# A change to a kernel

A Trainium2 kernel in Tile for eight cores. Each change is traced through the code before it is run; then its result is given, and at the end why.

## The inputs

From the reference program:

~~~python
D_MODEL = 1024
BATCH = 1
SEQ = 256
DEPTH = 2
FOX_HEADS = 8
FOX_DIM = 64
DSA_HEADS = 8
DSA_DIM = 64
IDX_HEADS = 8
IDX_DIM = 32
DSA_MAX_TOPK = 256
RET_HEADS = 4
RET_QK_DIM = 64
RET_V_DIM = 128
RET_CHUNK = 128
Q_BLOCK = 128
FFN_HIDDEN = ((8 * D_MODEL + 3 * 256 - 1) // (3 * 256)) * 256
ROPE_THETA = 10000.0
NORM_EPS = 1e-6
FOX_W = FOX_HEADS * FOX_DIM
DSA_W = DSA_HEADS * DSA_DIM
RET_QK_W = RET_HEADS * RET_QK_DIM
RET_V_W = RET_HEADS * RET_V_DIM
N_BRANCH = 3
IN_SIZES = (FOX_W, FOX_W, FOX_W, FOX_HEADS,
            DSA_W, DSA_DIM, DSA_DIM, IDX_HEADS * IDX_DIM, IDX_DIM, IDX_HEADS,
            RET_QK_W, RET_QK_W, RET_V_W, RET_V_W,
            N_BRANCH * D_MODEL)
IN_COLS = sum(IN_SIZES)
kernel_name = 'hybrid_fox_dsa_retention_block'
_drawn_inputs = setup_float32
def setup_float32(seed: int = 0) -> dict:
    key = jax.random.key(0)
    ks = jax.random.split(key, 17)
    def nrm(k, shape, scale):
        return jax.random.normal(k, shape, jnp.float32) * scale
    res_scale = (2.0 * DEPTH) ** -0.5
    return {
        'x': nrm(ks[0], (BATCH, SEQ, D_MODEL), 1.0),
        'ln1_g': 1.0 + nrm(ks[1], (DEPTH, D_MODEL), 0.05),
        'w_in': nrm(ks[2], (DEPTH, D_MODEL, IN_COLS), D_MODEL ** -0.5),
        'fox_b_f': 3.0 + nrm(ks[3], (DEPTH, FOX_HEADS), 0.5),
        'fox_q_norm': 1.0 + nrm(ks[4], (DEPTH, FOX_DIM), 0.05),
        'fox_k_norm': 1.0 + nrm(ks[5], (DEPTH, FOX_DIM), 0.05),
        'dsa_q_norm': 1.0 + nrm(ks[6], (DEPTH, DSA_DIM), 0.05),
        'dsa_k_norm': 1.0 + nrm(ks[7], (DEPTH, DSA_DIM), 0.05),
        'ret_out_norm': 1.0 + nrm(ks[8], (DEPTH, RET_HEADS, RET_V_DIM), 0.05),
        'w_fox_out': nrm(ks[9], (DEPTH, FOX_W, D_MODEL), FOX_W ** -0.5),
        'w_dsa_out': nrm(ks[10], (DEPTH, DSA_W, D_MODEL), DSA_W ** -0.5),
        'w_ret_out': nrm(ks[11], (DEPTH, RET_V_W, D_MODEL), RET_V_W ** -0.5),
        'w_o': nrm(ks[12], (DEPTH, D_MODEL, D_MODEL), D_MODEL ** -0.5 * res_scale),
        'ln2_g': 1.0 + nrm(ks[13], (DEPTH, D_MODEL), 0.05),
        'w_ffn_in': nrm(ks[14], (DEPTH, D_MODEL, 2 * FFN_HIDDEN), D_MODEL ** -0.5),
        'w_ffn_out': nrm(ks[15], (DEPTH, FFN_HIDDEN, D_MODEL), FFN_HIDDEN ** -0.5 * res_scale),
    }
def setup_float32(seed=0):
    import zlib
    import numpy as np
    out = dict(_drawn_inputs(seed))
    spreads = {}
    factors = {'fox_q_norm': 8.0,
     'fox_k_norm': 8.0,
     'dsa_q_norm': 8.0,
     'dsa_k_norm': 8.0,
     'ret_out_norm': 4.727}
    for name, (base, spread) in spreads.items():
        noise = np.random.default_rng([zlib.crc32(name.encode()), seed]).standard_normal(out[name].shape)
        drawn = base * np.exp(spread * noise) if base else spread * noise
        out[name] = jnp.asarray(drawn.astype(out[name].dtype))
    for name, factor in factors.items():
        out[name] = (out[name] * factor).astype(out[name].dtype)
    return out
def setup_inputs():
    return {k: jnp.asarray(v).astype(jnp.bfloat16) for k, v in setup_float32(0).items()}
~~~

## The kernel

This version passes the check below. Parts that the changes do not touch are left out, as marked.

~~~python
import numpy as np
import concourse.bass as bass
from concourse import mybir
from contextlib import ExitStack
BF, F16, F32 = mybir.dt.bfloat16, mybir.dt.float16, mybir.dt.float32
AL = mybir.AluOpType
AF = mybir.ActivationFunctionType
AX = mybir.AxisListType
ET = mybir.EngineType
CORES = ("core_a", "core_b", "hbm")
NEG = -1.0e30
MARK = -3.0e38
EPS = 1e-6
# ... lines 14 to 31 left out
def _tables():
    import ml_dtypes
    f = np.float32
    def rope(half):
        inv = (f(10000.0) ** (-np.arange(half, dtype=f) / f(half))).astype(f)
        ang = np.arange(256, dtype=f)[:, None] * inv[None, :]
        c, s = np.cos(ang).astype(f), np.sin(ang).astype(f)
        return np.concatenate([c, c], 1), np.concatenate([-s, s], 1)
    c64, s64 = rope(32)
# ... lines 41 to 45 left out
    t1 = {"ident": np.eye(128, dtype=f), "c32": tok(c32), "s32": tok(s32), "hsel": np.concatenate([blk, blk], 1),
          "bmask": np.repeat(blk, 32, axis=1),
          "ep": (np.arange(128)[:, None] % 32 == np.arange(32)[None, :]).astype(f)}
# ... lines 49 to 51 left out
    t2 = {"c64": tok(c64), "s64": tok(s64), "negU": -np.concatenate([up, np.ones((128, 128), f)], 1)}
# ... lines 53 to 58 left out
    idb = np.eye(128, dtype=f).astype(ml_dtypes.bfloat16)
    tabb = np.concatenate([maskd, sel.reshape(128, 512)], 1).astype(ml_dtypes.bfloat16)
    pc1 = np.zeros((8, 128, 64), f)
    pc2 = np.zeros((8, 128, 256), f)
    pcb = np.zeros((8, 32, 256), f)
    logg = np.log1p(-(2.0 ** (-5.0 - np.arange(4))))
    for r in range(8):
# ... lines 66 to 70 left out
        pc2[r] = dt_.reshape(2, 128, 128).transpose(1, 0, 2).reshape(128, 256)
        rows = r * 32 + np.arange(32)
        pc1[r, :, 0:32] = np.tile(c32[rows].T, (4, 1))
        pc1[r, :, 32:64] = np.tile(s32[rows].T, (4, 1))
        pcb[r] = np.where(k[None, :] <= rows[:, None], 0.0, NEG)
    return tab1, off1, tab2, off2, idb, tabb, pc1, pc2, pcb.astype(ml_dtypes.bfloat16)
def kernel(tc, ins, outs):
# ... lines 78 to 80 left out
    V, A, P, T, S = nc.vector, nc.scalar, nc.gpsimd, nc.tensor, nc.sync
# ... lines 82 to 89 left out
    pid = nc.partition_id()
    with ExitStack() as es:
# ... lines 92 to 94 left out
        def ps(name, bank, dt=F32):
            return pp.tile([128, 512 if dt == F32 else 1024], dt, name=name, tag=f"bank{bank}")
        def sb(shape, dt, name):
            return pool.tile(shape, dt, name=name)
        def w_(shape, dt, name):
            two = name in ("us", "gs2", "tt", "gu", "gs", "m8")
            return wk.tile(shape, dt, name=name, tag=name, bufs=2 if two else 1)
        xin = sb([128, 2, 128], BF, "xin")
        idb = sb([128, 128], BF, "idb")
        gl = sb([128, 2, 2], BF, "gl")
        glf = sb([128, 2, 2], F32, "glf")
        glh = sb([128, 2, 2], F32, "glh")
# ... lines 107 to 109 left out
        pc1 = sb([128, 64], F32, "pc1")
        pc2 = sb([128, 256], F32, "pc2")
# ... lines 112 to 116 left out
        def C(k):
            if k in off1:
                o, n = off1[k]
                return ct1[:, o:o + n]
            o, n = off2[k]
            return ct2[:, o:o + n]
        ident = C("ident")
        mskb = ctb[:, 0:128]
        selb = ctb[0:32, 128:640].rearrange("p (j q) -> p j q", j=4)
        hp = pid // 2
        par = pid % 2
        W = []
        for l in range(2):
            W.append(dict(
                wr=ins["w_in"][l].rearrange("(k p) c -> p k c", p=128), fr=ins["w_ffn_in"][l].rearrange("(k p) c -> p k c", p=128),
                WI=sb([128, 8, 297], BF, f"WI{l}"), WA=sb([128, 8, 512], BF, f"WA{l}"), WB=sb([128, 8, 256], BF, f"WB{l}"),
                WG=sb([128, 8, 384], BF, f"WG{l}"), WF=sb([128, 8, 704], BF, "WF"), WO2=sb([128, 3, 1024], BF, "WO2"),
                WFo=sb([64, 8, 128], BF, f"WFo{l}"), WDo=sb([64, 8, 128], BF, f"WDo{l}"), WRo=sb([128, 4, 128], BF, f"WRo{l}"),
                WO=sb([128, 8, 128], BF, f"WO{l}")))
        WS = [sb([128, 8, 256], BF, f"WS{l}") for l in range(2)]
        def swap_wi(E, l):
            dst = WS[l][:].rearrange("p k (a h d) -> p k a h d", a=8, h=2)
            src = W[l]["WI"][:, :, 0:256].rearrange("p k (a h d) -> p k a h d", a=8, h=2)
            for k in range(8):
                E.tensor_copy(dst[:, k], src[:, k, :, ::-1, :])
        def load_wi(l):
            d = W[l]
            for h in range(2):
                S.dma_start(out=d["WI"][:, h * 4:h * 4 + 4, 0:296], in_=d["wr"][:, h * 4:h * 4 + 4, 2184:2480])
# ... lines 146 to 152 stand in the diff
        def load_g(l):
            d, wr = W[l], W[l]["wr"]
            for b in range(3):
                S.dma_start(out=d["WG"][:, :, b * 128:(b + 1) * 128], in_=wr[:, :, bass.ds(pid * 128 + (4016 + b * 1024), 128)])
# ... lines 157 to 160 left out
        def load_o(l):
            d = W[l]
            S.dma_start(out=d["WFo"][:], in_=ins["w_fox_out"][l].rearrange("(r p) c -> p r c", p=64))
            S.dma_start(out=d["WRo"][:], in_=ins["w_ret_out"][l].rearrange("(r p) c -> p r c", p=128))
            S.dma_start(out=d["WDo"][:], in_=ins["w_dsa_out"][l].rearrange("(r p) c -> p r c", p=64))
            S.dma_start(out=d["WO"][:], in_=ins["w_o"][l].rearrange("(r p) c -> p r c", p=128))
        def load_f(l):
            d, fr = W[l], W[l]["fr"]
            for h in range(2):
                for u in range(2):
                    S.dma_start(out=d["WF"][:, h * 4:h * 4 + 4, u * 352:u * 352 + 352], in_=fr[:, h * 4:h * 4 + 4, bass.ds(pid * 352 + u * 2816, 352)])
# ... lines 172 to 175 left out
        A.dma_start(out=gl[:, 0, :], in_=ins["ln1_g"].rearrange("l p -> p l"))
        A.dma_start(out=idb[:], in_=idb_d[:, :])
# ... lines 178 to 202 left out
        R = dict(
            hi=sb([128, 8, 256], F16, "r_hi"), lo=sb([128, 8, 256], F16, "r_lo"),
            s1=sb([128, 8, 2], F32, "r_s1"), mk=sb([32, 8, 256], BF, "r_mk"),
            yf=sb([64, 8, 256], F16, "r_yf"), yr=sb([128, 8, 128], F16, "r_yr"),
            yd=sb([64, 8, 256], F16, "r_yd"), m=sb([128, 8, 256], F16, "r_m"),
            h2=sb([128, 8, 256], F16, "r_h2"), s2=sb([128, 8, 2], F32, "r_s2"),
            a2=sb([128, 8, 256], F16, "r_a2"))
        r_out = sb([128, 2, 8, 128], BF, "r_out")
# ... lines 211 to 213 left out
        def xchg(dst, src, pat=None, rearr=None):
            sem = sems.pop(0)
            kw = dict(repeat=pat) if rearr is None else dict(rearrange=rearr)
            inc = cc.remote_dma_broadcast_einops(dst, src, remote_sem=sem, **kw)
            cc.wait_inc(sem, inc, acquire=[dst])
        AGP = "R p f -> S p R f"
        es.enter_context(tc.manual_schedule(engines={ET.PE, ET.Activation, ET.DVE, ET.Pool}))
        zb = sb([128, 512], BF, "zb")
        P.memset(zb[:], 0.0)
        onesc = sb([128, 1], F32, "onesc")
# ... lines 224 to 231 stand in the diff
        xT = sb([128, 256], F32, "xT0")
        qcol = sb([128, 2, 2], F32, "qcol")
        ronh = sb([128, 2, 128], F32, "ronh")
        bff = sb([128, 2], F32, "bff")
        ctr = [sb([128, 2, 2, 64], F32, f"ctr{l}") for l in range(2)]
        str_ = [sb([128, 2, 2, 64], F32, f"str{l}") for l in range(2)]
        warm(12)
        pt = ps("ps_x", 0, BF)
        for i in range(2):
            T.transpose(pt[:, i * 128:(i + 1) * 128], xin[:, i, :], idb[:])
        V.tensor_copy(glf[:, 0, :], gl[:, 0, :])
        V.tensor_copy(xT[:], pt[:, 0:256])
        A.activation(id16[:], idb[:], AF.Copy)
        def derive_rope(l):
            gsw = qk2[:, l].rearrange("p g (h d) -> p g h d", h=2)[:, :, ::-1, :]
            for i in range(2):
                cv = C("c64")[:, i * 64:(i + 1) * 64].unsqueeze(1).to_broadcast([128, 2, 64])
                P.tensor_tensor(ctr[l][:, i], cv, qk2[:, l], op=AL.mult)
                sv = C("s64")[:, i * 64:(i + 1) * 64].rearrange("p (h d) -> p h d", h=2)
# ... lines 251 to 260 left out
        def sums(x, s_dst):
# ... lines 262 to 269 left out
        def rstd_of(s_recv, nm):
            ms = w_([128, 2], F32, "rs_ms")
            V.tensor_reduce(ms[:], s_recv[:].rearrange("p r j -> p j r"), axis=AX.X, op=AL.add)
            var = w_([128, 2], F32, "rs_var")
            V.tensor_scalar(var[:], ms[:], 1.0 / 1024, EPS, op0=AL.mult, op1=AL.add)
            rstd = w_([128, 2], F32, "rstd" + nm)
            P.tensor_tensor(rstd[:], var[:], nhalf[:, 0:2], op=AL.pow)
            return rstd
        def bcast_of(rstd, nm):
            pb = ps("ps_bc", 2)
            for j in range(2):
                T.matmul(pb[:, j * 128:(j + 1) * 128], lhsT=rstd[:, j:j + 1].to_broadcast([128, 128]), rhs=ident, start=True, stop=True)
            rbc = w_([128, 256], F32, "rbc")
            A.activation(rbc[:], pb[:, 0:256], AF.Copy)
            return rbc
        class Soft:
# ... lines 286 to 292 left out
            def vmax(self, i):
                n = 128 * (i + 1)
                self.nmx[i] = w_([128, 1], F32, f"nm{self.nm}{i}")
                V.tensor_reduce(self.nmx[i][:], self.st[:, self.offs[i]:self.offs[i] + n], axis=AX.X, op=AL.max, negate=True)
            def exp(self, i):
                n = 128 * (i + 1)
                self.pe[i] = w_([128, 256], F16, f"pe{self.nm}{i}")
                self.rs[i] = w_([128, 1], F32, f"rs{self.nm}{i}")
                A.activation(self.pe[i][:, 0:n], self.st[:, self.offs[i]:self.offs[i] + n], AF.Exp, bias=self.nmx[i][:], accum_out=self.rs[i][:])
            def norm(self, i):
                n = 128 * (i + 1)
                ri = w_([128, 1], F32, f"ri{self.nm}{i}")
                V.reciprocal(ri[:], self.rs[i][:])
                self.pn[i] = w_([128, 256], F16, f"pn{self.nm}{i}")
                V.tensor_scalar(self.pn[i][:, 0:n], self.pe[i][:, 0:n], ri[:], None, op0=AL.mult)
            def trans(self, i):
                if i == 0:
                    self.ptp = ps("ptp" + self.nm, self.bk_pt, F16)
                for kt in range(i + 1):
                    b = i + kt
                    T.transpose(self.ptp[:, b * 128:(b + 1) * 128], self.pn[i][:, kt * 128:(kt + 1) * 128], id16[:])
            def cpt(self, i):
                A.activation(self.pt[:, i:2 * i + 1, :], self.ptp[:, i * 128:(2 * i + 1) * 128].rearrange("p (b q) -> p b q", q=128), AF.Copy)
            def pv(self, i):
                if i == 0:
                    self.yps = ps("yps" + self.nm, self.bk_y)
                for kt in range(i + 1):
                    T.matmul(self.yps[0:64, i * 128:(i + 1) * 128], lhsT=self.v16[:, kt, self.vo:self.vo + 64], rhs=self.pt[:, i + kt, :],
                             start=(kt == 0), stop=(kt == i))
            def cy(self, i):
                A.activation(self.y[:, i * 128:(i + 1) * 128], self.yps[0:64, i * 128:(i + 1) * 128], AF.Copy)
        hi_t = w_([128, 256], F16, "ns_hi")
        V.tensor_scalar(hi_t[:], xT[:], glf[:, 0, 0:1], None, op0=AL.mult)
        for l in range(2):
            w, r = W[l], R
            hi, lo = r["hi"], r["lo"]
            WI = w["WI"]
# ... lines 330 to 338 stand in the diff
                swap_wi(V, 0)
            V.tensor_copy(own[:, 0], hi[:, :, bass.ds(pid * 32, 32)])
            def idx_pass(q):
                h = (hi, lo)[q]
# ... lines 343 to 347 left out
                for g in range(2):
                    for k in range(8):
                        T.matmul(pQ[:, g * 32:(g + 1) * 32], lhsT=WI[:, k, g * 128:(g + 1) * 128], rhs=own[:, q, k, :],
                                 start=(st0 and g == 0 and k == 0), stop=False)
                    if g == 0:
                        for k in range(8):
                            T.matmul(pQ[0:32, 128:136], lhsT=own[:, q, k, :], rhs=WI[:, k, 288:296],
                                 start=False, stop=False)
                    for k in range(8):
                        T.matmul(pQ[:, 64 + g * 32:64 + (g + 1) * 32], lhsT=WS[l][:, k, g * 128:(g + 1) * 128], rhs=own[:, q, k, :],
                                 start=False, stop=(sp0 and g == 1 and k == 7))
            idx_pass(0)
            rstd = rstd_of(r["s1"], "a")
            ckr = w_([128, 2, 32], F32, "ckr")
            skr = w_([128, 2, 32], F32, "skr")
            rb32 = rstd[:].unsqueeze(2).to_broadcast([128, 2, 32])
            P.tensor_tensor(ckr[:], C("c32").rearrange("p (i d) -> p i d", i=2), rb32, op=AL.mult)
            P.tensor_tensor(skr[:], C("s32").rearrange("p (i d) -> p i d", i=2), rb32, op=AL.mult)
            V.tensor_copy(own[:, 1], lo[:, :, bass.ds(pid * 32, 32)])
            idx_pass(1)
            pKv = pK[:, 0:82].rearrange("p (i c) -> p i c", i=2)
            ka, kb = w_([128, 2, 32], F32, "ka"), w_([128, 2, 32], F32, "kb")
            qa, qb = w_([128, 2, 32], F32, "qa"), w_([128, 2, 32], F32, "qb")
# ... lines 371 to 428 stand in the diff
            wkb = w_([32, 256], F32, "wkb")
            cur, nxt = pC[0:32, 0:256], wka
            for it in range(8):
                m8 = w_([32, 8], F32, "m8")
                V.max(m8[:], cur if it == 0 else cur[:])
                V.match_replace(nxt[:], m8[:], cur if it == 0 else cur[:], MARK)
# ... lines 435 to 693 stand in the diff
                tt = w_([128, 256], F32, "tt")
                A.activation(tt[0:n], gs2[0:n], AF.Tanh, scale=0.5)
                V.tensor_tensor(us[0:n], pu[c][0:n, 256:512], rbc2[0:n], op=AL.mult)
# ... lines 697 to 735 stand in the diff
~~~

## The check

Each version is built for the chip and then run in the instruction-level simulator with its race detector on. The run must end, and the outputs must be finite and agree with the reference within bounds. A version can fail by a data race, a semaphore race, a deadlock, NaN or inf, wrong values, a read of memory that it has not written, or a refusal by the build. The simulator fills memory that was never written with NaN and refuses most reads of bytes that still belong to an earlier tile. Tile gives a tile its slot at its first write; tiles of one tag take their slots in the order in which the code first writes them, while other ready work may be reordered; a deadlock over slots is found when the kernel is built.

## Change 1, to the kernel above

~~~diff
--- before.py
+++ after.py
@@ -146,7 +146,7 @@
             S.dma_start(out=d["WI"][:, :, 296:297], in_=d["wr"][:, :, bass.ds(pid + 1536, 1)])
         def load_a(l):
             d, wr = W[l], W[l]["wr"]
-            for j, (base, idx, n) in enumerate([(0, pid, 64), (1544, pid, 64), (512, pid, 64), (2056, None, 64),
+            for j, (base, idx, n) in enumerate([(1544, pid, 64), (2056, None, 64), (0, pid, 64), (512, pid, 64),
                                                 (2480, hp, 64), (2736, hp, 64), (1024, pid, 64), (2120, None, 64)]):
                 src = wr[:, :, base:base + 64] if idx is None else wr[:, :, bass.ds(idx * n + base, n)]
                 S.dma_start(out=d["WA"][:, :, j * 64:(j + 1) * 64], in_=src)
@@ -224,8 +224,8 @@
         P.memset(onesc[:], 1.0)
         nhalf = sb([128, 8], F32, "nhalf")
         P.memset(nhalf[:], -0.5)
-        dum = ps("dum", 7)
         def warm(n, cols=512):
+            dum = ps("dum", 7)
             for _ in range(n):
                 T.matmul(dum[:, 0:cols], lhsT=zb[:, 0:128], rhs=zb[:, 0:cols], start=True, stop=True)
         id16 = sb([128, 128], F16, "id16")
@@ -330,9 +330,9 @@
             xchg(hi[:], hi_t[:], AGP)
             lo_t = w_([128, 256], F16, "ns_lo")
             V.scalar_tensor_tensor(lo_t[:], xT[:], glf[:, 0, l:l + 1], hi_t[:], op0=AL.mult, op1=AL.subtract)
+            xchg(lo[:], lo_t[:], AGP)
             sums(xT, r["s1"])
-            xchg(lo[:], lo_t[:], AGP)
-            warm(8)
+            warm(4)
             own = w_([128, 2, 8, 32], F16, "own")
             pK, pQ = ps("pK", 0), ps("pQ", 1)
             if l == 0:
@@ -371,58 +371,56 @@
             V.tensor_tensor(ka[:], pKv[:, :, 0:32], ckr[:], op=AL.mult)
             V.tensor_tensor(kb[:].rearrange("p i (h d) -> p i h d", h=2), pKv[:, :, 0:32].rearrange("p i (h d) -> p i h d", h=2)[:, :, ::-1, :],
                             skr[:].rearrange("p i (h d) -> p i h d", h=2), op=AL.mult)
-            V.tensor_tensor(qa[:], pQ[:, 0:64].rearrange("p (g q) -> p g q", g=2), pc1[:, 0:32].unsqueeze(1).to_broadcast([128, 2, 32]), op=AL.mult)
             ik4 = w_([128, 2, 4, 32], F32, "ik4")
             V.tensor_tensor(ik4[:], ka[:].unsqueeze(2).to_broadcast([128, 2, 4, 32]), kb[:].unsqueeze(2).to_broadcast([128, 2, 4, 32]), op=AL.add)
             iw = w_([32, 8], F32, "iw")
             A.activation(iw[:], pQ[0:32, 128:136], AF.Copy)
+            V.tensor_tensor(qa[:], pQ[:, 0:64].rearrange("p (g q) -> p g q", g=2), pc1[:, 0:32].unsqueeze(1).to_broadcast([128, 2, 32]), op=AL.mult)
             V.tensor_tensor(qb[:], pQ[:, 64:128].rearrange("p (g q) -> p g q", g=2), pc1[:, 32:64].unsqueeze(1).to_broadcast([128, 2, 32]), op=AL.mult)
-            pkt = ps("pkt", 2)
-            rbc_done = False
-            pA = [ps("pA0", 5), ps("pA1", 6)]
-            def a_hi(i, k):
-                T.matmul(pA[i][:, 0:512], lhsT=hi[:, k, i * 128:(i + 1) * 128], rhs=w["WA"][:, k, :], start=(k == 0), stop=False)
-            def a_lo(i, k):
-                T.matmul(pA[i][:, 0:256], lhsT=lo[:, k, i * 128:(i + 1) * 128], rhs=w["WA"][:, k, 0:256], start=False, stop=(k == 7))
-            if l == 0:
-                warm(2)
-            else:
-                for k in range(4):
-                    a_hi(0, k)
-            for i in range(2):
-                T.transpose(pkt[:, i * 128:(i + 1) * 128], ik4[:, i].rearrange("p a d -> p (a d)"), ident)
-            T.matmul(pkt[:, 256:264], lhsT=C("e")[0:32, :], rhs=iw[:], start=True, stop=True)
-            ikT = w_([128, 256], F32, "ikT")
-            A.activation(ikT[:], pkt[:, 0:256], AF.Copy)
             V.tensor_tensor(qa[:], qa[:], qb[:], op=AL.add)
             bd = w_([128, 2, 4, 32], F32, "bd")
             V.tensor_tensor(bd[:], qa[:].unsqueeze(2).to_broadcast([128, 2, 4, 32]),
                             C("bmask").rearrange("p (a q) -> p a q", a=4).unsqueeze(1).to_broadcast([128, 2, 4, 32]), op=AL.mult)
+            pkt = ps("pkt", 2)
+            for i in range(2):
+                T.transpose(pkt[:, i * 128:(i + 1) * 128], ik4[:, i].rearrange("p a d -> p (a d)"), ident)
+            ikT = w_([128, 256], F32, "ikT")
+            A.activation(ikT[:], pkt[:, 0:256], AF.Copy)
+            piw = ps("piw", 4)
+            T.matmul(piw[:, 0:8], lhsT=C("e")[0:32, :], rhs=iw[:], start=True, stop=True)
             iwt = w_([128, 2, 4], F32, "iwt")
-            V.tensor_tensor(iwt[:], pkt[:, 256:264].rearrange("p (g a) -> p g a", g=2), C("hsel").rearrange("p (g a) -> p g a", g=2), op=AL.mult)
+            V.tensor_tensor(iwt[:], piw[:, 0:8].rearrange("p (g a) -> p g a", g=2), C("hsel").rearrange("p (g a) -> p g a", g=2), op=AL.mult)
             iws = w_([128, 2], F32, "iws")
             V.tensor_reduce(iws[:], iwt[:], axis=AX.X, op=AL.add)
             epw = w_([128, 2, 32], F32, "epw")
             for g in range(2):
                 V.tensor_scalar(epw[:, g], C("ep"), iws[:, g:g + 1], None, op0=AL.mult)
-            if l == 0:
-                warm(2)
-            else:
-                for k in range(4, 8):
-                    a_hi(0, k)
-            pS = ps("pS", 3)
+            pAd = ps("pAd", 5)
+            def proj(bank, c0, n, i, h, k, start, stop):
+                T.matmul(bank, lhsT=(hi, lo)[h][:, k, i * 128:(i + 1) * 128], rhs=w["WA"][:, k, c0:c0 + n], start=start, stop=stop)
+            def qk_steps(bank, c0):
+                for i in range(2):
+                    for h in range(2):
+                        for k in range(8):
+                            proj(bank[:, i * 128:(i + 1) * 128], c0, 128, i, h, k, i == 0 and h == 0 and k == 0, i == 1 and h == 1 and k == 7)
+                            yield
+            dsteps = qk_steps(pAd, 0)
+            def fill(st, n):
+                for _ in range(n):
+                    if next(st, 1) == 1:
+                        return
+            if l == 1:
+                fill(dsteps, 6)
+            pS = [ps("pS0", 3), ps("pS1", 6)]
+            rel = [w_([128, 256], F32, f"rel{g}") for g in range(2)]
             for g in range(2):
-                T.matmul(pS[:, g * 256:(g + 1) * 256], lhsT=bd[:, g].rearrange("p a q -> p (a q)"), rhs=ikT[:], start=True, stop=True)
-            rel = [w_([128, 256], F32, f"rel{g}") for g in range(2)]
-            A.activation(rel[0][:], pS[:, 0:256], AF.Relu)
-            V.tensor_scalar(rel[1][:], pS[:, 256:512], 0.0, None, op0=AL.max)
+                T.matmul(pS[g][:, 0:256], lhsT=bd[:, g].rearrange("p a q -> p (a q)"), rhs=ikT[:], start=True, stop=True)
+            A.activation(rel[0][:], pS[0][:, 0:256], AF.Relu)
+            V.tensor_scalar(rel[1][:], pS[1][:, 0:256], 0.0, None, op0=AL.max)
             pC = ps("pC", 4)
             T.matmul(pC[0:32, 0:256], lhsT=idb[0:32, 0:32], rhs=pcb[:], start=True, stop=False)
-            if l == 0:
-                warm(1)
-            else:
-                for k in range(3):
-                    a_lo(0, k)
+            if l == 1:
+                fill(dsteps, 4)
             for g in range(2):
                 T.matmul(pC[0:32, 0:256], lhsT=epw[:, g], rhs=rel[g][:], start=False, stop=(g == 1))
             wka = w_([32, 256], F32, "wka")
@@ -435,259 +433,261 @@
                 cur, nxt = nxt, (wkb if nxt is wka else wka)
             mk = w_([32, 256], BF, "mk")
             V.tensor_scalar(mk[:], cur[:], MARK, NEG, op0=AL.not_equal, op1=AL.mult)
-            if l == 0:
+            fill(dsteps, 99)
+            pAf = ps("pAf", 6)
+            fill(qk_steps(pAf, 128), 99)
+            pArv = ps("pArv", 1)
+            for i in range(2):
                 for k in range(8):
-                    a_hi(0, k)
-                for k in range(3):
-                    a_lo(0, k)
-            for k in range(3, 8):
-                a_lo(0, k)
-            for k in range(8):
-                a_hi(1, k)
-            for k in range(8):
-                a_lo(1, k)
+                    proj(pArv[:, i * 256:(i + 1) * 256], 256, 256, i, 0, k, k == 0, k == 7)
             pBk = ps("pB", 0)
             if l == 0:
                 P.tensor_copy(bff[:], bf2[:, :, 0])
                 derive_rope(0)
                 derive_misc()
+            rj = [rstd[:, i:i + 1] for i in range(2)]
+            ss = [w_([128, 2, 2], F32, f"ss{f}") for f in range(2)]
+            fs = [w_([128, 2, 2], F32, f"fs{f}") for f in range(2)]
+            As = w_([128, 2, 384], F32, "As")
+            v16 = w_([128, 2, 128], F16, "v16")
+            qsq = w_([128, 64], F32, "qsq")
+            def nrm_sq(f, bank):
+                for i in range(2):
+                    for g in range(2):
+                        A.activation(qsq[:], bank[:, i * 128 + g * 64:i * 128 + (g + 1) * 64], AF.Square, scale=rj[i], accum_out=ss[f][:, i, g:g + 1])
+            def nrm_pow(f):
+                P.tensor_scalar(ss[f][:], ss[f][:], 1.0 / 64, EPS, op0=AL.mult, op1=AL.add)
+                P.tensor_tensor(ss[f][:], ss[f][:], nhalf[:, 0:4].rearrange("p (i g) -> p i g", i=2), op=AL.pow)
+                P.tensor_tensor(fs[f][:], ss[f][:], rstd[:].unsqueeze(2).to_broadcast([128, 2, 2]), op=AL.mult)
+            def nrm_scale(f, bank):
+                for i in range(2):
+                    for g in range(2):
+                        A.activation(As[:, i, f * 128 + g * 64:f * 128 + (g + 1) * 64], bank[:, i * 128 + g * 64:i * 128 + (g + 1) * 64], AF.Copy,
+                                     scale=fs[f][:, i, g:g + 1])
+            t1 = w_([128, 2, 2, 64], F32, "t1")
+            t2 = w_([128, 2, 2, 64], F32, "t2")
+            def rope(E, c0, ctab, stab):
+                v = As[:, :, c0:c0 + 128].rearrange("p i (a d) -> p i a d", a=2)
+                E.tensor_tensor(t1[:], v, ctab, op=AL.mult)
+                for i in range(2):
+                    E.tensor_tensor(t2[:, i].rearrange("p a (h d) -> p a h d", h=2), v[:, i].rearrange("p a (h d) -> p a h d", h=2)[:, :, ::-1, :],
+                                    stab(i), op=AL.mult)
+                E.tensor_tensor(v, t1[:], t2[:], op=AL.add)
+            nrm_sq(0, pAd)
+            nrm_pow(0)
             z = w_([128, 2], F32, "z")
             for i in range(2):
-                A.activation(z[:, i:i + 1], pKv[:, i, 40:41], AF.Identity, bias=bff[:, l:l + 1], scale=rstd[:, i:i + 1])
-            az, ez, lz, lf = (w_([128, 2], F32, n) for n in ("az", "ez", "lz", "lf"))
+                A.activation(z[:, i:i + 1], pKv[:, i, 40:41], AF.Identity, bias=bff[:, l:l + 1], scale=rj[i])
+            az, ez, lz, lf, e1, ey = (w_([128, 2], F32, n) for n in ("az", "ez", "lz", "lf", "e1", "ey"))
             A.activation(az[:], z[:], AF.Abs)
             A.activation(ez[:], az[:], AF.Exp, scale=-1.0)
-            A.activation(lz[:], ez[:], AF.Ln, bias=1.0)
+            P.tensor_scalar(lz[:], ez[:], 0.6931472, None, op0=AL.mult)
+            P.tensor_scalar(e1[:], ez[:], 1.0, None, op0=AL.add)
+            nrm_sq(1, pAf)
+            def newton():
+                A.activation(ey[:], lz[:], AF.Exp, scale=-1.0)
+                P.tensor_tensor(ey[:], ey[:], e1[:], op=AL.mult)
+                P.scalar_tensor_tensor(lz[:], ey[:], -1.0, lz[:], op0=AL.add, op1=AL.add)
+            nrm_scale(0, pAd)
+            nrm_pow(1)
+            newton()
+            rope(P, 0, ctr[l][:], lambda i: str_[l][:, i].rearrange("p a (h d) -> p a h d", h=2))
+            for i in range(2):
+                A.activation(As[:, i, 256:384], pArv[:, i * 256:i * 256 + 128], AF.Copy, scale=rj[i])
+            newton()
+            nrm_scale(1, pAf)
+            for i in range(2):
+                A.activation(v16[:, i, :], pArv[:, i * 256 + 128:i * 256 + 256], AF.Copy, scale=rj[i])
+            newton()
             P.tensor_scalar(lf[:], z[:], 0.0, None, op0=AL.min)
             P.tensor_tensor(lf[:], lf[:], lz[:], op=AL.subtract)
-            ss = w_([128, 2, 4], F32, "ss")
-            fs = w_([128, 2, 4], F32, "fs")
-            As = w_([128, 2, 384], F32, "As")
-            v16 = w_([128, 2, 128], F16, "v16")
-            rj = [rstd[:, i:i + 1] for i in range(2)]
-            qsq = w_([128, 2, 256], F32, "qsq")
-            def nrm_sq(i):
-                for g in range(4):
-                    A.activation(qsq[:, i, g * 64:(g + 1) * 64], pA[i][:, g * 64:(g + 1) * 64], AF.Square, scale=rj[i], accum_out=ss[:, i, g:g + 1])
-                P.tensor_scalar(ss[:, i, :], ss[:, i, :], 1.0 / 64, EPS, op0=AL.mult, op1=AL.add)
-                P.tensor_tensor(ss[:, i, :], ss[:, i, :], nhalf[:, 0:4], op=AL.pow)
-                P.tensor_scalar(fs[:, i, :], ss[:, i, :], rj[i], None, op0=AL.mult)
-            def nrm_scale(i):
-                for g in (1, 3, 0, 2):
-                    A.activation(As[:, i, g * 64:(g + 1) * 64], pA[i][:, g * 64:(g + 1) * 64], AF.Copy, scale=fs[:, i, g:g + 1])
-            dv_ = As[:, :, 0:256].rearrange("p i (a b d) -> p i a b d", a=2, b=2)[:, :, :, 1, :]
-            rv_ = As[:, :, 256:384].rearrange("p i (a d) -> p i a d", a=2)
-            t1 = w_([128, 2, 2, 64], F32, "t1")
-            t2 = w_([128, 2, 2, 64], F32, "t2")
-            def rope_d(E, i):
-                E.tensor_tensor(t1[:, i], dv_[:, i], ctr[l][:, i], op=AL.mult)
-                E.tensor_tensor(t2[:, i].rearrange("p a (h d) -> p a h d", h=2), dv_[:, i].rearrange("p a (h d) -> p a h d", h=2)[:, :, ::-1, :],
-                                str_[l][:, i].rearrange("p a (h d) -> p a h d", h=2), op=AL.mult)
-                E.tensor_tensor(dv_[:, i], t1[:, i], t2[:, i], op=AL.add)
-            u1 = w_([128, 2, 2, 64], F32, "u1")
-            u2 = w_([128, 2, 2, 64], F32, "u2")
-            def rope_r(E, i):
-                E.tensor_tensor(u1[:, i], rv_[:, i], C("c64")[:, i * 64:(i + 1) * 64].unsqueeze(1).to_broadcast([128, 2, 64]), op=AL.mult)
-                E.tensor_tensor(u2[:, i].rearrange("p a (h d) -> p a h d", h=2), rv_[:, i].rearrange("p a (h d) -> p a h d", h=2)[:, :, ::-1, :],
-                                C("s64")[:, i * 64:(i + 1) * 64].rearrange("p (h d) -> p h d", h=2).unsqueeze(1).to_broadcast([128, 2, 2, 32]), op=AL.mult)
-                E.tensor_tensor(rv_[:, i], u1[:, i], u2[:, i], op=AL.add)
-            def ev(i):
-                A.activation(As[:, i, 256:384], pA[i][:, 256:384], AF.Copy, scale=rj[i])
-                A.activation(v16[:, i, :], pA[i][:, 384:512], AF.Copy, scale=rj[i])
-            nrm_sq(0)
-            ev(0)
-            nrm_sq(1)
-            nrm_scale(0)
-            ev(1)
             for h in range(2):
                 for i in range(2):
                     for k in range(8):
                         T.matmul(pBk[:, h * 256 + i * 128:h * 256 + (i + 1) * 128], lhsT=hi[:, k, i * 128:(i + 1) * 128],
                                  rhs=w["WB"][:, k, h * 128:(h + 1) * 128], start=(k == 0), stop=(k == 7))
-            rbc = bcast_of(rstd, "a")
+            pTd = ps("pTd", 3)
+            qkd = w_([64, 512], F32, "qkd")
+            for i in range(2):
+                for a in range(2):
+                    T.transpose(pTd[0:64, a * 256 + i * 128:a * 256 + (i + 1) * 128], As[:, i, a * 64:(a + 1) * 64], ident)
+            A.activation(qkd[:, 0:256], pTd[0:64, 0:256], AF.Copy, scale=0.125)
+            A.activation(qkd[:, 256:512], pTd[0:64, 256:512], AF.Copy)
+            pTf = ps("pTf", 4)
+            qkf = w_([64, 512], F32, "qkf")
+            for i in range(2):
+                for a in range(2):
+                    T.transpose(pTf[0:64, a * 256 + i * 128:a * 256 + (i + 1) * 128], As[:, i, 128 + a * 64:128 + (a + 1) * 64], ident)
+            for a in range(2):
+                A.activation(qkf[:, a * 256:(a + 1) * 256], pTf[0:64, a * 256:(a + 1) * 256], AF.Copy, scale=qcol[0:64, l, a:a + 1])
+            negU = C("negU")
+            sD, sF = ps("sD", 5), ps("sF", 6)
+            for i in range(2):
+                n, o = 128 * (i + 1), 128 * i
+                T.matmul(sD[:, o:o + n], lhsT=qkd[:, i * 128:(i + 1) * 128], rhs=qkd[:, 256:256 + n], start=(i == 0), stop=False)
+                T.matmul(sD[:, o + i * 128:o + n], lhsT=idb[:], rhs=mskb, start=False, stop=False)
+            for i in range(2):
+                n, o = 128 * (i + 1), 128 * i
+                T.matmul(sF[:, o:o + n], lhsT=lf[:, 0:1].to_broadcast([128, 128]), rhs=negU[:, 0:n], start=(i == 0), stop=False)
+                if i == 1:
+                    T.matmul(sF[:, o + 128:o + 256], lhsT=lf[:, 1:2].to_broadcast([128, 128]), rhs=negU[:, 0:128], start=False, stop=False)
+                T.matmul(sF[:, o + i * 128:o + n], lhsT=idb[:], rhs=mskb, start=False, stop=False)
+                T.matmul(sF[:, o:o + n], lhsT=qkf[:, i * 128:(i + 1) * 128], rhs=qkf[:, 256:256 + n], start=False, stop=(i == 1))
             rv16 = w_([128, 2, 128], F16, "rv16")
             for i in range(2):
                 A.activation(rv16[:, i, :], pBk[:, i * 128:(i + 1) * 128], AF.Copy, scale=rj[i])
+            rope(P, 256, C("c64").rearrange("p (i d) -> p i d", i=2).unsqueeze(2).to_broadcast([128, 2, 2, 64]),
+                 lambda i: C("s64")[:, i * 64:(i + 1) * 64].rearrange("p (h d) -> p h d", h=2).unsqueeze(1).to_broadcast([128, 2, 2, 32]))
             ro = w_([128, 1], F32, "ro")
             P.tensor_copy(ro[:], rstd[:, bass.ds(par, 1)])
             zg = w_([128, 128], F32, "zg")
             A.activation(zg[:], pBk[:, bass.ds(par * 128 + 256, 128)], AF.Copy, scale=ro[:])
             tg = w_([128, 128], F32, "tg")
             A.activation(tg[:], zg[:], AF.Tanh, scale=0.5)
-            rope_d(P, 0)
-            nrm_scale(1)
-            pG = [ps("pG01", 1), ps("pG2", 2)]
-            for b in range(3):
-                for k in range(8):
-                    T.matmul(pG[b // 2][:, (b % 2) * 256:(b % 2) * 256 + 256], lhsT=w["WG"][:, k, b * 128:(b + 1) * 128], rhs=hi[:, k, :], start=(k == 0), stop=(k == 7))
             xchg(r["mk"][:], mk[:], AGP)
-            rope_r(P, 0)
-            rope_d(V, 1)
-            rope_r(V, 1)
             sg = w_([128, 128], F32, "sg")
             P.tensor_tensor(zg[:], zg[:], ronh[:, l], op=AL.mult)
             P.tensor_tensor(sg[:], tg[:], zg[:], op=AL.mult)
             P.tensor_tensor(sg[:], sg[:], zg[:], op=AL.add)
-            pT = ps("pT", 3)
-            prT = ps("prT", 4)
-            qkT = w_([128, 2, 256], F32, "qkT")
-            negU = C("negU")
-            pTv = pT[:, 0:512].rearrange("p (a q) -> p a q", a=2)
-            for i in range(2):
-                for a in range(2):
-                    T.transpose(pT[:, a * 256 + i * 128:a * 256 + (i + 1) * 128], As[:, i, a * 128:(a + 1) * 128], ident)
-                if i == 0:
-                    for a in range(2):
-                        A.activation(qkT[:, a, 0:128], pT[:, a * 256:a * 256 + 128], AF.Copy, scale=qcol[:, l, a:a + 1])
-            for a in range(2):
-                A.activation(qkT[:, a, 128:256], pT[:, a * 256 + 128:a * 256 + 256], AF.Copy, scale=qcol[:, l, a:a + 1])
-            qT, kT = qkT[:, 0], qkT[:, 1]
+            prT = ps("prT", 7)
             for i in range(2):
                 for a in range(2):
                     T.transpose(prT[0:64, a * 256 + i * 128:a * 256 + (i + 1) * 128], As[:, i, 256 + a * 64:320 + a * 64], ident)
+            rbc = bcast_of(rstd, "a")
             rqT = w_([64, 128], F16, "rqT")
             rkT = w_([64, 256], F16, "rkT")
+            fx = Soft("f", sF, 4, 0, 0, v16)
+            ds_ = Soft("d", sD, 3, 6, 64, v16)
+            fx.vmax(0)
+            fx.vmax(1)
+            fx.exp(0)
             A.activation(rqT[:], prT[0:64, bass.ds(par * 128, 128)], AF.Copy)
             A.activation(rkT[:], prT[0:64, 256:512], AF.Copy)
-            sF, sD = ps("sF", 5), ps("sD", 6)
-            for i in range(2):
-                n = 128 * (i + 1)
-                o = 128 * i
-                T.matmul(sF[:, o:o + n], lhsT=lf[:, 0:1].to_broadcast([128, 128]), rhs=negU[:, 0:n], start=(i == 0), stop=False)
-                if i == 1:
-                    T.matmul(sF[:, o + 128:o + 256], lhsT=lf[:, 1:2].to_broadcast([128, 128]), rhs=negU[:, 0:128], start=False, stop=False)
-                T.matmul(sF[:, o + i * 128:o + n], lhsT=idb[:], rhs=mskb, start=False, stop=False)
-            for i in range(2):
-                n = 128 * (i + 1)
-                o = 128 * i
-                T.matmul(sD[:, o:o + n], lhsT=qT[64:128, i * 128:(i + 1) * 128], rhs=kT[64:128, 0:n], start=(i == 0), stop=False)
-                T.matmul(sD[:, o + i * 128:o + n], lhsT=idb[:], rhs=mskb, start=False, stop=False)
-            for i in range(2):
-                n = 128 * (i + 1)
-                o = 128 * i
-                T.matmul(sF[:, o:o + n], lhsT=qT[0:64, i * 128:(i + 1) * 128], rhs=kT[0:64, 0:n], start=False, stop=(i == 1))
-            pAT = ps("pAT", 3)
+            fx.exp(1)
+            pAT = ps("pAT", 7)
             for k in range(2):
                 T.matmul(pAT[:, k * 128:(k + 1) * 128], lhsT=rkT[:, k * 128:(k + 1) * 128], rhs=rqT[:], start=True, stop=True)
-            fx = Soft("f", sF, 4, 0, 0, v16)
-            ds_ = Soft("d", sD, 2, 1, 64, v16)
+            fx.norm(0)
+            at = w_([128, 2, 128], F16, "at")
+            V.tensor_tensor(at[:], pAT[:, 0:256].rearrange("p (k q) -> p k q", k=2), pc2[:].rearrange("p (k q) -> p k q", k=2), op=AL.mult)
             th = w_([128, 3, 256], F32, "th")
+            pG = [ps("pG01", 1), ps("pG2", 2)]
+            def gate_mm(b):
+                for k in range(8):
+                    T.matmul(pG[b // 2][:, (b % 2) * 256:(b % 2) * 256 + 256], lhsT=w["WG"][:, k, b * 128:(b + 1) * 128], rhs=hi[:, k, :], start=(k == 0), stop=(k == 7))
             def gate(b):
                 gs = w_([128, 256], F32, "gs")
                 V.tensor_tensor(gs[:], pG[b // 2][:, (b % 2) * 256:(b % 2) * 256 + 256], rbc[:], op=AL.mult)
                 A.activation(th[:, b, :], gs[:], AF.Tanh, scale=0.5)
-            gate(0)
-            gate(1)
-            gate(2)
-            fx.vmax(0)
-            fx.vmax(1)
-            at = w_([128, 2, 128], F16, "at")
-            V.tensor_tensor(at[:], pAT[:, 0:256].rearrange("p (k q) -> p k q", k=2), pc2[:].rearrange("p (k q) -> p k q", k=2), op=AL.mult)
-            fx.exp(0)
-            fx.exp(1)
-            for i in range(2):
-                n = 128 * (i + 1)
-                o = 128 * i
+            gate_mm(0)
+            for i in range(2):
+                n, o = 128 * (i + 1), 128 * i
                 for j in range(4):
                     T.matmul(sD[:, o:o + n], lhsT=selb[:, j, :], rhs=r["mk"][:, i * 4 + j, 0:n], start=False, stop=(i == 1 and j == 3))
-            pO = ps("pO", 3)
+            fx.norm(1)
+            ds_.vmax(0)
+            ds_.exp(0)
+            ds_.vmax(1)
+            ds_.exp(1)
+            fx.trans(0)
+            fx.trans(1)
+            pO = ps("pO", 7)
             for k in range(2):
                 T.matmul(pO[:, 256:384], lhsT=at[:, k, :], rhs=rv16[:, k, :], start=(k == 0), stop=(k == 1))
-            ds_.vmax(0)
-            fx.norm(0)
-            ds_.vmax(1)
-            ds_.exp(0)
-            fx.norm(1)
-            ds_.exp(1)
+            gate_mm(1)
             osq = w_([128, 128], F32, "osq")
             oss = w_([128, 1], F32, "oss")
             A.activation(osq[:], pO[:, 256:384], AF.Square, accum_out=oss[:])
-            fx.trans(0)
-            fx.trans(1)
-            fx.cpt(0)
             ds_.norm(0)
             ds_.norm(1)
+            V.tensor_scalar(oss[:], oss[:], 1.0 / 128, EPS, op0=AL.mult, op1=AL.add)
+            orr = w_([128, 1], F32, "orr")
+            P.tensor_tensor(orr[:], oss[:], nhalf[:, 0:1], op=AL.pow)
+            yr = w_([128, 128], F16, "yr")
+            V.scalar_tensor_tensor(yr[:], pO[:, 256:384], orr[:], sg[:], op0=AL.mult, op1=AL.mult)
+            fx.cpt(0)
+            fx.cpt(1)
             ds_.trans(0)
             ds_.trans(1)
+            fx.pv(0)
+            fx.pv(1)
             ds_.cpt(0)
             ds_.cpt(1)
             ds_.pv(0)
             ds_.pv(1)
+            fx.cy(0)
+            fx.cy(1)
             ds_.cy(0)
             ds_.cy(1)
-            V.tensor_scalar(oss[:], oss[:], 1.0 / 128, EPS, op0=AL.mult, op1=AL.add)
-            orr = w_([128, 1], F32, "orr")
-            P.tensor_tensor(orr[:], oss[:], nhalf[:, 0:1], op=AL.pow)
+            xchg(r["yf"][:], fx.y[:], AGP)
             xchg(r["yd"][:], ds_.y[:], AGP)
-            yr = w_([128, 128], F16, "yr")
-            V.scalar_tensor_tensor(yr[:], pO[:, 256:384], orr[:], sg[:], op0=AL.mult, op1=AL.mult)
-            pyr = ps("pyr", 3, F16)
+            pyr = ps("pyr", 5, F16)
             T.transpose(pyr[:, 0:128], yr[:], id16[:])
             yrT = w_([128, 128], F16, "yrT")
             A.activation(yrT[:], pyr[:, 0:128], AF.Copy)
             xchg(r["yr"][:], yrT[:], AGP)
-            fx.cpt(1)
-            fx.pv(0)
-            fx.pv(1)
-            fx.cy(0)
-            fx.cy(1)
-            xchg(r["yf"][:], fx.y[:], AGP)
-            warm(10)
-            pd = ps("pd", 6)
+            gate_mm(2)
+            gate(0)
+            gate(1)
+            gate(2)
+            warm(3)
+            pf = ps("pf", 4)
+            for k in range(8):
+                T.matmul(pf[:, 0:256], lhsT=w["WFo"][:, k, :], rhs=r["yf"][:, k, :], start=(k == 0), stop=(k == 7))
+            mf = w_([128, 256], F32, "mf")
+            V.scalar_tensor_tensor(mf[:], th[:, 0, :], 1.0, pf[:, 0:256], op0=AL.add, op1=AL.mult)
+            pd = ps("pd", 3)
             for k in range(8):
                 T.matmul(pd[:, 0:256], lhsT=w["WDo"][:, k, :], rhs=r["yd"][:, k, :], start=(k == 0), stop=(k == 7))
             md = w_([128, 256], F32, "md")
             V.scalar_tensor_tensor(md[:], th[:, 1, :], 1.0, pd[:, 0:256], op0=AL.add, op1=AL.mult)
-            pr = ps("pr", 3)
-            for k in range(4):
-                T.matmul(pr[:, 0:256], lhsT=w["WRo"][:, k, :], rhs=r["yr"][:, 2 * k:2 * k + 2, :].rearrange("p a q -> p (a q)"), start=(k == 0), stop=(k == 3))
+            V.tensor_tensor(md[:], md[:], mf[:], op=AL.add)
             mr = w_([128, 256], F32, "mr")
-            V.scalar_tensor_tensor(mr[:], th[:, 2, :], 1.0, pr[:, 0:256], op0=AL.add, op1=AL.mult)
-            V.tensor_tensor(md[:], md[:], mr[:], op=AL.add)
-            mf = w_([128, 256], F32, "mf")
             mg = w_([128, 256], F16, "mg")
-            pf = ps("pf", 4)
+            pr = [ps("pr0", 0), ps("pr1", 6)]
+            for i in range(2):
+                c = slice(i * 128, (i + 1) * 128)
+                for k in range(4):
+                    T.matmul(pr[i][:, 0:128], lhsT=w["WRo"][:, k, :], rhs=r["yr"][:, 2 * k + i, :], start=(k == 0), stop=(k == 3))
+                V.scalar_tensor_tensor(mr[:, c], th[:, 2, c], 1.0, pr[i][:, 0:128], op0=AL.add, op1=AL.mult)
+                V.tensor_tensor(mg[:, c], md[:, c], mr[:, c], op=AL.add)
+            xchg(r["m"][:], mg[:], AGP)
+            warm(6)
+            h2_t = w_([128, 256], F16, "ns_hi")
+            x1 = sb([128, 256], F32, f"x1_{l}")
+            po = [ps("po0", 3), ps("po1", 5)]
             for i in range(2):
                 c = slice(i * 128, (i + 1) * 128)
                 for k in range(8):
-                    T.matmul(pf[:, c], lhsT=w["WFo"][:, k, :], rhs=r["yf"][:, k, c], start=(k == 0), stop=(k == 7))
-                V.scalar_tensor_tensor(mf[:, c], th[:, 0, c], 1.0, pf[:, c], op0=AL.add, op1=AL.mult)
-                V.tensor_tensor(mg[:, c], md[:, c], mf[:, c], op=AL.add)
-            xchg(r["m"][:], mg[:], AGP)
+                    T.matmul(po[i][:, 0:128], lhsT=w["WO"][:, k, :], rhs=r["m"][:, k, c], start=(k == 0), stop=(k == 7))
+                V.scalar_tensor_tensor(x1[:, c], po[i][:, 0:128], 0.5, xT[:, c], op0=AL.mult, op1=AL.add)
+                V.tensor_scalar(h2_t[:, c], x1[:, c], glf[:, 1, l:l + 1], None, op0=AL.mult)
+            xchg(r["h2"][:], h2_t[:], AGP)
+            sums(x1, r["s2"])
+            warm(5)
             xg = w_([128, 256], F32, "xg")
-            P.tensor_scalar(xg[:], xT[:], glf[:, 1, l:l + 1], None, op0=AL.mult)
-            warm(10)
-            h2_t = w_([128, 256], F16, "ns_hi")
-            po = ps("po", 0)
-            for i in range(2):
-                c = slice(i * 128, (i + 1) * 128)
+            hh = w_([128, 3, 256], F16, "hh")
+            pu = [ps(f"pu{c}", (0, 1, 6)[c]) for c in range(3)]
+            def up_mm(c, q):
+                n = 128 if c < 2 else 96
                 for k in range(8):
-                    T.matmul(po[:, c], lhsT=w["WO"][:, k, :], rhs=r["m"][:, k, c], start=(k == 0), stop=(k == 7))
-                V.scalar_tensor_tensor(h2_t[:, c], po[:, c], glh[:, 1, l:l + 1], xg[:, c], op0=AL.mult, op1=AL.add)
-            xchg(r["h2"][:], h2_t[:], AGP)
-            x1 = sb([128, 256], F32, f"x1_{l}")
-            V.scalar_tensor_tensor(x1[:], po[:, 0:256], 0.5, xT[:], op0=AL.mult, op1=AL.add)
-            sums(x1, r["s2"])
+                    T.matmul(pu[c][0:n, q * 256:(q + 1) * 256], lhsT=w["WF"][:, k, q * 352 + c * 128:q * 352 + c * 128 + n], rhs=r["h2"][:, k, :],
+                             start=(k == 0), stop=(k == 7))
+            up_mm(0, 0)
+            rstd2 = rstd_of(r["s2"], "b")
+            up_mm(0, 1)
+            rbc2 = bcast_of(rstd2, "b")
             if l == 0:
                 P.tensor_scalar(xg[:], x1[:], glf[:, 0, 1:2], None, op0=AL.mult)
                 derive_rope(1)
                 swap_wi(P, 1)
-            warm(8)
-            hh = w_([128, 3, 256], F16, "hh")
-            rbc2 = None
-            pu = [ps(f"pu{c}", (3, 1, 6)[c]) for c in range(3)]
+            a2s = w_([128, 8, 256], F16, "a2s")
+            pj = [ps(f"pj{b}", (3, 4, 5, 0)[b]) for b in range(4)]
             for c in range(3):
                 n = 128 if c < 2 else 96
-                for q, base in ((0, 0), (1, 352)):
-                    for k in range(8):
-                        T.matmul(pu[c][0:n, q * 256:(q + 1) * 256], lhsT=w["WF"][:, k, base + c * 128:base + c * 128 + n], rhs=r["h2"][:, k, :],
-                                 start=(k == 0), stop=(k == 7))
-                    if rbc2 is None:
-                        rstd2 = rstd_of(r["s2"], "b")
-                    elif c == 0:
-                        pass
-                if c == 0:
-                    rbc2 = bcast_of(rstd2, "b")
+                if c:
+                    up_mm(c, 0)
+                    up_mm(c, 1)
                 us = w_([128, 256], F32, "us")
                 gs2 = w_([128, 256], F32, "gs2")
                 V.tensor_tensor(gs2[0:n], pu[c][0:n, 0:256], rbc2[0:n], op=AL.mult)
@@ -697,39 +697,45 @@
                 gu = w_([128, 256], F32, "gu")
                 V.tensor_tensor(gu[0:n], gs2[0:n], us[0:n], op=AL.mult)
                 V.scalar_tensor_tensor(hh[0:n, c, :], tt[0:n], 1.0, gu[0:n], op0=AL.add, op1=AL.mult)
-            a2s = w_([128, 8, 256], F16, "a2s")
-            pj = [ps(f"pj{b}", (0, 2, 4, 5)[b]) for b in range(4)]
+            for c in range(3):
+                n = 128 if c < 2 else 96
+                for b in range(4):
+                    for jj in range(2):
+                        j = 2 * b + jj
+                        T.matmul(pj[b][:, jj * 256:jj * 256 + 256], lhsT=w["WO2"][0:n, c, j * 128:(j + 1) * 128], rhs=hh[0:n, c, :],
+                                 start=(c == 0 and jj == 0), stop=(c == 2 and jj == 1))
             for b in range(4):
-                for jj in range(2):
-                    j = 2 * b + jj
-                    for c in range(3):
-                        n = 128 if c < 2 else 96
-                        T.matmul(pj[b][:, jj * 256:jj * 256 + 256], lhsT=w["WO2"][0:n, c, j * 128:(j + 1) * 128], rhs=hh[0:n, c, :], start=(c == 0), stop=(c == 2))
-                    if jj:
-                        A.activation(a2s[:, j, :], pj[b][:, jj * 256:jj * 256 + 256], AF.Copy)
-                    else:
-                        V.tensor_copy(a2s[:, j, :], pj[b][:, jj * 256:jj * 256 + 256])
+                dst, src = a2s[:, 2 * b:2 * b + 2, :], pj[b][:, 0:512].rearrange("p (j q) -> p j q", j=2)
+                if b % 2:
+                    A.activation(dst, src, AF.Copy)
+                else:
+                    V.tensor_copy(dst, src)
             xchg(r["a2"][:], a2s[:], rearr="R p S f -> S p R f")
-            warm(10)
-            px = ps("px", 1)
+            warm(5)
+            px = [ps("px0", 1), ps("px1", 6)]
             x2 = sb([128, 256], F32, f"x2_{l}")
             if l == 0:
                 hi_t = w_([128, 256], F16, "ns_hi")
             for i in range(2):
                 c = slice(i * 128, (i + 1) * 128)
                 for k in range(8):
-                    T.matmul(px[:, c], lhsT=id16[:], rhs=r["a2"][:, k, c], start=(k == 0), stop=(k == 7))
+                    T.matmul(px[i][:, 0:128], lhsT=id16[:], rhs=r["a2"][:, k, c], start=(k == 0), stop=(k == 7))
                 if l == 0:
-                    V.scalar_tensor_tensor(hi_t[:, c], px[:, c], glh[:, 0, 1:2], xg[:, c], op0=AL.mult, op1=AL.add)
+                    V.scalar_tensor_tensor(hi_t[:, c], px[i][:, 0:128], glh[:, 0, 1:2], xg[:, c], op0=AL.mult, op1=AL.add)
                 else:
-                    V.scalar_tensor_tensor(x2[:, c], px[:, c], 0.5, x1[:, c], op0=AL.mult, op1=AL.add)
+                    V.scalar_tensor_tensor(x2[:, c], px[i][:, 0:128], 0.5, x1[:, c], op0=AL.mult, op1=AL.add)
             if l == 0:
-                V.scalar_tensor_tensor(x2[:], px[:, 0:256], 0.5, x1[:], op0=AL.mult, op1=AL.add)
+                for i in range(2):
+                    c = slice(i * 128, (i + 1) * 128)
+                    V.scalar_tensor_tensor(x2[:, c], px[i][:, 0:128], 0.5, x1[:, c], op0=AL.mult, op1=AL.add)
             xT = x2
-        pz = ps("pz", 0)
+        pz = [ps("pz0", 0), ps("pz1", 3)]
+        ob = sb([128, 2, 128], BF, "ob")
         for i in range(2):
-            T.transpose(pz[:, i * 128:(i + 1) * 128], xT[:, i * 128:(i + 1) * 128], ident)
-        ob = sb([128, 2, 128], BF, "ob")
-        V.tensor_copy(ob[:], pz[:, 0:256].rearrange("p (i f) -> p i f", i=2))
+            T.transpose(pz[i][:, 0:128], xT[:, i * 128:(i + 1) * 128], ident)
+            if i:
+                V.tensor_copy(ob[:, i], pz[i][:, 0:128])
+            else:
+                A.activation(ob[:, i], pz[i][:, 0:128], AF.Copy)
         xchg(r_out[:], ob[:], "R p a f -> S p a R f")
         S.dma_start(out=out[0].rearrange("(i p) f -> p i f", p=128), in_=r_out[:].rearrange("p i r f -> p i (r f)"))
~~~

### Trace

1. Hunks in order.
- `load_a`: the order of the eight 64-column blocks of `WA`.
- `warm`: `dum` becomes a fresh bank-7 tile on each call.
- Layer start: `xchg(lo...)` moves before `sums`; there are fewer warm matmuls.
- Indexer: `piw` on bank 4, `pS` split over banks 3 and 6, `pAd` (5) filled by a generator.
- Projections: `pAf` (6), `pArv` (1); `ss`/`fs` per branch, `qsq` smaller, one `rope`, Newton steps replace `Ln`.
- Attention: `pTd` (3), `pTf` (4), `qkd`/`qkf`, `sD` (5), `sF` (6), `prT`/`pAT`/`pO` (7); exchanges reordered.
- Output: `pf` 4, `pd` 3, `pr` 0/6, `po` 3/5, `pu` 0/1/6, `pj` 3/4/5/0, `px` 1/6, `pz` 0/3.

2. `WA` blocks. Now j=0 is 1544 (DSA q), 1 is 2056 (DSA k), 2 is 0 (Fox q), 3 is 512 (Fox k), then retention q and k, Fox v, DSA v. `qk_steps(pAd, 0)` takes columns 0:128 and `qk_steps(pAf, 128)` takes 128:256. `proj(pArv..., 256, 256, ...)` takes 256:512. `As[:, i, 256:384]` receives retention q,k, and `v16` receives Fox v in 0:64 and DSA v in 64:128, matching `Soft("f", ..., 0, v16)` and `Soft("d", ..., 64, v16)`. Every reader follows the new layout.

3. Generator accumulation. Does one `start` per bank suffice? First trip i=0,h=0,k=0 has start; columns 0:128 then accumulate 16 products. Trip 17 (i=1,h=0,k=0) writes columns 128:256 without start, over bits the first start cleared. The Trainium skill's PSUM page says such a write overwrites, and later ones add. The last trip i=1,h=1,k=7 has stop. `next(st, 1)` yields None until exhaustion, so `fill(dsteps, 99)` finishes the remaining 22 of 32 in layer 1 (6+4 already done), or all 32 in layer 0. The intervening matmuls use banks 3, 6 and 4, never 5. Sound.

4. Other groups. `pArv`: i=1's start clears bits of i=0's finished half but not its data. `gate_mm(1)` does the same after b=0 is complete. `pj`: c=0,jj=0 starts each bank; c=0,jj=1 overwrites cleared columns 256:512; c=1 and c=2 add. The c=2 matmul contracts 96 rows but still outputs 128 partitions. `sD` starts at i=0, and its i=1 columns 128:384 are overwritten first; the mask products then add. `sF` follows the same pattern. No start falls inside an open group.

5. Bank order: could a first write precede an older tile's last reader in the engines' code order?
- Bank 0: `ps_x`, `pK` (read by `z`), `pB` (`rv16`, `zg`), `ypsf` (`cy`), `pr0`, `pu0`, `pj3`, `pz0`.
- Bank 1: `pQ` (`iw`, `qa`, `qb`), `pArv` (`As`, `v16`), `pG01`, `pu1`, `px0`.
- Bank 2: `pkt`, `ps_bc`, `pG2`, `ps_bc`.
- Bank 3: `pS0`, `pTd`, `ptpd`, `pd`, `po0`, `pj0`, `pz1`.
- Bank 4: `piw` (read by `iwt` before `pC` starts), `pC`, `pTf`, `ptpf`, `pf`, `pj1`.
- Bank 5: `pAd`, `sD`, `pyr`, `po1`, `pj2`.
- Bank 6: `pS1`, `pAf`, `sF`, `ypsd`, `pr1`, `pu2`, `px1`.
- Bank 7: `dum`, `prT`, `pAT`, `pO`, `dum`; `yr` reads `pO` before `warm(3)`.

In each chain the last reader stands above the next first write, so code order itself satisfies every slot wait. The body of `sums` is left out, bank included; at both calls all printed PSUM tiles made earlier have had their readers issued, so any bank serves.

6. Norm and rope. `nrm_sq` accumulates (rstd·x)² into `ss[f][:, i, g:g+1]`. `nrm_pow` forms the inverse root and multiplies by rstd broadcast over g. `nrm_scale` then scales the raw PSUM value by both factors, as the removed code did. `rope(P, 0, ...)` multiplies view [128,2,2,64] by `ctr[l]`, whose axes are i, group, 64; `t2` uses swapped halves and signed sines. The retention call broadcasts `c64` over the group axis. Pool reads only SBUF here. `derive_rope(0)` precedes layer 0's use.

7. DSA scaling. The removed path used `qcol` rows 64:128; the new one uses 0.125 for q and 1 for k. The lines setting `qcol` are left out. The gains of these groups sit in `ctr`/`str_` through `qk2`, and 64^-0.5 is 0.125. Fox still uses rows 0:64, which were its rows under the old 128-wide transpose. Consistent.

8. Newton. Is ln(1+e) reached? Start 0.693e, then y ← y−1+(1+e)exp(−y). The starting error is at most about 0.06; three trips give about 2e-3, 2e-6, then rounding and the Exp table's error. `e1` and `lz` are written before the first trip, and `lf` subtracts after the third. `P.scalar_tensor_tensor` is new on Pool; its operands are equal-shaped SBUF fp32 tiles with an immediate. The Trainium skill does not say that this form is refused there, so a residual doubt stays.

9. Attention operands. `pTd[0:64, a*256+i*128...]` holds q in 0:256 and k in 256:512, both on partitions 0–63, so `lhsT` and `rhs` share K=64. `rqT`/`rkT` are copied before `pAT` takes bank 7. `rope(P, 256, ...)` precedes `prT`'s transposes.

10. Remote buffers across layers. `hi` is last read by `gate_mm(2)`, which feeds `th`, `mr`, `mg`, the `m` exchange and finally `a2`; layer 1's `hi` can be sent only after every core's `a2`. `lo` feeds `pAd`/`pAf` and hence the attention outputs; `mk` feeds `sD` and `yd`. `a2` is read by `px` before the next `hi` exists. There are still 11 exchanges per layer plus one, so `sems.pop(0)` is called as often as before.

11. Tail. `pr[i]` reads `r["yr"][:, 2*k+i, :]`, head k and half i. `x1` halves are complete before `sums`. `h2_t` equals x1·g, algebraically the old value. `xg` is first written and read only in layer 0; layer 1 merely names it. SBUF: `u1`, `u2`, `qkT` and most of `qsq` leave about 5.8 KiB, against 4 KiB for `qkd`/`qkf` plus small tiles.

12. Weighing. No certain fault emerged. The riskiest new access is the interleaved `pAd` group, closed by its single start and private bank 5. The Pool `scalar_tensor_tensor` is the remaining possibility, a build refusal. The forecast is that the version passes.

Verdict before the run: it passes the check (chance of passing: 83 in 100).

### Result

The version was refused by the build.

~~~text
ValueError: I-634: Engine Pool is invalid for TensorScalarPtr instruction. Must be DVE. A scalar_tensor_tensor runs only on the Vector engine (DVE), and the compiler refuses the program. Use nc.vector.scalar_tensor_tensor
~~~

## Trying a fix

Step 8 of the trace already named this fault as its residual doubt: the message's Pool scalar_tensor_tensor is the last line of newton(), which updates lz from ey with the immediate -1.0. It is the only such Pool call printed, so that one line moves to the Vector engine.

~~~diff
--- before.py
+++ after.py
@@ -488,5 +488,5 @@
                 A.activation(ey[:], lz[:], AF.Exp, scale=-1.0)
                 P.tensor_tensor(ey[:], ey[:], e1[:], op=AL.mult)
-                P.scalar_tensor_tensor(lz[:], ey[:], -1.0, lz[:], op0=AL.add, op1=AL.add)
+                V.scalar_tensor_tensor(lz[:], ey[:], -1.0, lz[:], op0=AL.add, op1=AL.add)
             nrm_scale(0, pAd)
             nrm_pow(1)
~~~

The instruction now runs on an engine that accepts it, with the same fp32 operands and arithmetic, so the refusal closes. The step waits for Pool's product and the next Exp waits for it; Vector's earlier work, the match_replace rounds and mk, does not depend on these steps, so no cycle forms. No tile or space is added. What remains is a second fault that the refusal hid, in bank order or exchange order. Chance of passing: 82 in 100.

The patched version passed the check.

The run confirms the cause and that nothing else printed fails the check; the patched version was not run on a chip. The patch cures the fault and keeps the Newton steps. It gives up only that the update sits on Pool beside its product. Keeping the update on Pool as a `tensor_scalar` and a `tensor_tensor` is another possible mend.

## Why change 1 failed

The rule comes from the build: the engine that issues an operation must accept it, whatever its operands' shapes and memory. Before the change the logarithm was one ScalarE `Ln` activation, and each printed `scalar_tensor_tensor` was a `V.` call, so nothing printed asked Pool for that form.

On a chip. The build refuses this version, so no program exists and nothing reaches a chip.

The trace in hindsight. Step 8 stopped too early. It singled out the line as "new on Pool", checked that its operands are "equal-shaped SBUF fp32 tiles with an immediate", and left the engine itself as a residual doubt. Legal operands do not make an operation legal on an engine. Step 12 kept the build refusal as a possibility but ranked the `pAd` group as riskier.

The printed code gave a strong hint, though not the rule: each other `scalar_tensor_tensor`, before and after the change, is a `V.` call, while the printed Pool arithmetic is otherwise spelled with `tensor_scalar` and `tensor_tensor`. The Trainium skill's VectorE page also lists `scalar_tensor_tensor` among the operations whose SBUF inputs' start partitions the compiler back end compares.

Step 4 on `sD` holds. So does step 8's error estimate: the initial error peaks near 0.06, and each trip leaves about half the square of the error before it, until rounding and the Exp table's error dominate.

To carry over. When a change issues an operation on an engine where the kernel never issued it, check that the engine accepts that operation, separately from its operands' memory and shapes. A `scalar_tensor_tensor` belongs on Vector; on Pool it has to be split into operations that Pool accepts, here a `tensor_scalar` and a `tensor_tensor`.
